# A change to a kernel

A Trainium2 kernel in Tile. Each change is traced through the code before it is run; then its result is given, and at the end why.

## The inputs

From the reference program:

~~~python
D_MODEL = 1024
BATCH = 1
SEQ = 1024
DEPTH = 2
CONV_WIDTH_MIX = D_MODEL // 2
CONV_GROUPS = 8
CONV_K = 3
DIFF_HEADS = 4
DIFF_HEAD_DIM = 64
DIFF_WIDTH = DIFF_HEADS * 2 * DIFF_HEAD_DIM
IN_WIDTH = 3 * CONV_WIDTH_MIX + 3 * DIFF_WIDTH
SPLITS = [CONV_WIDTH_MIX, 2 * CONV_WIDTH_MIX, 3 * CONV_WIDTH_MIX,
          3 * CONV_WIDTH_MIX + DIFF_WIDTH, 3 * CONV_WIDTH_MIX + 2 * DIFF_WIDTH]
Q_BLOCK = 128
ROPE_THETA = 10000.0
SUBLN_EPS = 1e-5
RWKV_HEAD = 64
RWKV_HEADS = D_MODEL // RWKV_HEAD
LORA_DECAY = 64
LORA_AAA = 64
LORA_MV = 32
LORA_GATE = 160
GN_EPS = 64e-5
D_FF = 2816
FFN_CONV_K = 3
DN_ALPHA = (2 * DEPTH) ** 0.25
DN_BETA = (8 * DEPTH) ** -0.25
LN_EPS = 1e-5
N_EVEN = (DEPTH + 1) // 2
N_ODD = DEPTH // 2
kernel_name = 'hybrid_shortconv_diffattn_rwkv7_deepnorm'
~~~

The reference program's inputs, by name, type and shape:

~~~text
x: float32 [1, 1024, 1024]
ev_w_in: float32 [1, 1024, 3072]
ev_conv_w: float32 [1, 3, 512]
ev_lam_q1: float32 [1, 64]
ev_lam_k1: float32 [1, 64]
ev_lam_q2: float32 [1, 64]
ev_lam_k2: float32 [1, 64]
ev_subln_g: float32 [1, 128]
ev_w_out: float32 [1, 1024, 1024]
rw_mix: float32 [1, 6, 1024]
rw_w_r: float32 [1, 1024, 1024]
rw_w_k: float32 [1, 1024, 1024]
rw_w_v: float32 [1, 1024, 1024]
rw_w_o: float32 [1, 1024, 1024]
rw_w0: float32 [1, 1024]
rw_w1: float32 [1, 1024, 64]
rw_w2: float32 [1, 64, 1024]
rw_a0: float32 [1, 1024]
rw_a1: float32 [1, 1024, 64]
rw_a2: float32 [1, 64, 1024]
rw_g1: float32 [1, 1024, 160]
rw_g2: float32 [1, 160, 1024]
rw_k_k: float32 [1, 1024]
rw_k_a: float32 [1, 1024]
rw_r_k: float32 [1, 16, 64]
rw_gn_g: float32 [1, 1024]
rw_gn_b: float32 [1, 1024]
rw_v0: float32 [0, 1024]
rw_v1: float32 [0, 1024, 32]
rw_v2: float32 [0, 32, 1024]
ffn_w_up: float32 [2, 1024, 5632]
ffn_conv_w: float32 [2, 3, 5632]
ffn_conv_b: float32 [2, 5632]
ffn_w_down: float32 [2, 2816, 1024]
ln1_g: float32 [2, 1024]
ln1_b: float32 [2, 1024]
ln2_g: float32 [2, 1024]
ln2_b: float32 [2, 1024]
~~~

## The kernel

This version passes the check below. Parts that the changes do not touch are left out, as marked.

~~~python
import itertools
import math
from contextlib import ExitStack
import numpy as np
import concourse.bass as bass
import concourse.tile as tile
from concourse import mybir
from concourse._compat import with_exitstack
F32 = mybir.dt.float32
F32R = mybir.dt.float32r
AF = mybir.ActivationFunctionType
ALU = mybir.AluOpType
AX = mybir.AxisListType
P = 128
T = 1024
D = 1024
KT = D // P
FF = 2816
NC = FF // P
ALPHA = 4.0 ** 0.25
LN_EPS = 1e-5
GN_EPS = 64e-5
SUB_EPS = 1e-5
LAM_INIT = 0.8 - 0.6 * math.exp(-0.0)
DECAY_C = math.exp(-0.5)
NEG = -1.0e30
AHEAD = 1500
FILL0 = (1, 1, 1, 1, 2, 2, 2, 2)
LOADS = (2, 0, 0, 6)
OPS = (1, 2, 2, 2, 0, 2, 2, 3)
FILL2 = (1, 1, 1, 1, 2, 2, 2, 2)
FILL3 = (3, 2, 1, 0, 0, 0, 0, 0)
_cols = {}
_n = 0
for _name, _w in (
    ("conv", 12), ("subg", 1),
    ("f0w", 132), ("f0b", 44), ("f1w", 132), ("f1b", 44),
    ("mix", 48), ("w0", 8), ("a0", 8), ("kk", 8), ("ka", 8), ("rk", 8), ("gng", 8), ("gnb", 8),
    ("l0g", 8), ("l0b", 8), ("l1g", 8), ("l1b", 8), ("l2g", 8), ("l2b", 8),
):
    _cols[_name] = (_n, _w)
    _n += _w
NPAR = _n
class Kern:
    def __init__(self, ctx, tc, ins, out):
        self.ctx, self.tc, self.nc = ctx, tc, tc.nc
        self.ins, self.out = ins, out
        nc = self.nc
        self.uid = 0
        self.pu = ctx.enter_context(tc.tile_pool(name="pu", bufs=40))
        self.pw = ctx.enter_context(tc.tile_pool(name="pw", bufs=6))
        self.pr = ctx.enter_context(tc.tile_pool(name="pr", bufs=2))
        self.ph = ctx.enter_context(tc.tile_pool(name="ph", bufs=2))
        self.ps = ctx.enter_context(tc.tile_pool(name="ps", bufs=4))
        self.pc = ctx.enter_context(tc.tile_pool(name="pc", bufs=1))
        self.pA = ctx.enter_context(tc.tile_pool(name="pA", bufs=2, space=bass.MemoryType.PSUM))
        self.pB = ctx.enter_context(tc.tile_pool(name="pB", bufs=4, space=bass.MemoryType.PSUM))
        self.pd = ctx.enter_context(tc.tile_pool(name="pd", bufs=1, space=bass.MemoryType.DRAM))
        self.par = self.pc.tile([P, NPAR], F32, name="par")
        self.ident = self.pc.tile([P, P], F32, name="ident")
        self.mhalf = self.pc.tile([P, 16], F32, name="mhalf")
        nc.vector.memset(self.mhalf, -0.5)
    def nm(self, s):
        self.uid += 1
        return f"{s}_{self.uid}"
    def U(self, s="u", dt=F32, shape=(P, 1024)):
        return self.pu.tile(list(shape), dt, tag="u", name=self.nm(s))
    def W(self, s="w", dt=F32R):
        return self.pw.tile([P, 1024], dt, tag="w", name=self.nm(s))
    def RAW(self, s="raw"):
        return self.pr.tile([P, 1024], F32, tag="raw", name=self.nm(s))
    def H(self, s="h"):
        return self.ph.tile([P, 512], F32, tag="h", name=self.nm(s))
    def S(self, w, s="s", tag=None, bufs=None):
        kw = {"bufs": bufs} if bufs else {}
        return self.ps.tile([P, w], F32, tag=tag or f"s{w}", name=self.nm(s), **kw)
    def A(self, s="psA"):
        return self.pA.tile([P, 1024], F32, tag="A", name=self.nm(s))
    def B(self, s="psB"):
        return self.pB.tile([P, 512], F32, tag="B", name=self.nm(s))
    def pc_(self, name, i=0):
        o, w = _cols[name]
        return self.par[:, o + i:o + i + 1]
    def split(self, raw, hi, lo):
        self.nc.scalar.copy(hi, raw)
        self.nc.vector.tensor_sub(lo, raw, hi.bitcast(F32))
    def load_split(self, src, alloc, s="w"):
        raw = self.RAW()
        self.nc.sync.dma_start(raw, src)
        hi, lo = alloc(s + "h", F32R), alloc(s + "l", F32R)
        self.split(raw, hi, lo)
        return hi, lo
    def load_split2(self, src, alloc, s="w", eng=None):
        raw = self.U(s + "r")
        self.nc.sync.dma_start(raw, src)
        hi, lo = alloc(s + "h", F32R), alloc(s + "l", F32R)
        if eng is None:
            self.nc.scalar.copy(hi, raw)
        else:
            eng.tensor_copy(hi, raw)
        self.nc.vector.tensor_sub(lo, raw, hi.bitcast(F32))
        return hi, lo
    def mm3(self, ps, ah, al, bh, bl, first, last):
        nc = self.nc
        nc.tensor.matmul(ps, ah, bh, start=first, stop=False)
        nc.tensor.matmul(ps, ah, bl, start=False, stop=False)
        nc.tensor.matmul(ps, al, bh, start=False, stop=last)
    def split_half(self, src, s="x"):
        t = self.U(s, F32R)
        self.nc.scalar.copy(t[:, :512], src)
        self.nc.vector.tensor_sub(t[:, 512:], src, t[:, :512].bitcast(F32))
        return t
    def col_tile(self, ps, wh, wl, xs, h):
        for kt in range(KT):
            ks = slice(kt * P, kt * P + P)
            x = xs[h][kt]
            self.mm3(ps, wh[:, ks], wl[:, ks], x[:, :512], x[:, 512:], kt == 0, kt == KT - 1)
    def ln_stats(self, r):
        nc = self.nc
        st = self.S(12, "bst")
        for j in range(2):
            nc.vector.bn_stats(st[:, j * 6:j * 6 + 6], r[:, j * 512:j * 512 + 512])
        mv = self.S(2, "mv")
        nc.vector.bn_aggr(mv, st)
        rs = self.S(1, "rstd")
        nc.gpsimd.tensor_scalar(rs, mv[:, 1:2], 1.0, LN_EPS, ALU.mult, ALU.add)
        nc.gpsimd.tensor_tensor(rs, rs, self.mhalf[:, 0:1], op=ALU.pow)
        return mv, rs
    def ln_norm(self, r):
        mv, rs = self.ln_stats(r)
        self.nc.vector.tensor_scalar(r, r, mv[:, 0:1], rs, ALU.subtract, ALU.mult)
        return r
    def bc_row(self, src_row, scale=None):
        t = self.U("bc")
        self.nc.sync.dma_start(t, src_row.broadcast_to([P, D]))
        if scale is not None:
            self.nc.gpsimd.tensor_scalar(t, t, scale, 0.0, ALU.mult, ALU.add)
        return t
    def ln_affine(self, dst, z, gbc, bbc, eng):
        eng.tensor_tensor(dst, z, gbc, op=ALU.mult)
        eng.tensor_tensor(dst, dst, bbc, op=ALU.add)
    def to_channels(self, zs, half, gname, bname, xs=None, xf=None):
        nc = self.nc
        hs = slice(half * 512, half * 512 + 512)
        for kt in range(KT):
# ... lines 146 to 224 left out
        ws = []
        for kt in range(KT):
# ... lines 227 to 242 left out
    def mixer0(self, then):
        nc, ins = self.nc, self.ins
        win = ins["win"]
        load_w = lambda ct: self.load_split(win[ct], self.W, "wi")
        first = [self.load_split2(win[12 + 4 * which], self.W, "wi") for which in range(2)]
        xs = [[], []]
        for kt in range(KT):
# ... lines 250 to 258 left out
        mneg = self.pc.tile([P, P], F32, tag="sq", name="mneg")
        ones = self.pc.tile([P, 1], F32, name="ones")
# ... lines 261 to 264 left out
        subg = self.pc.tile([P, 1], F32, name="subg")
        nc.gpsimd.tensor_scalar(subg, self.pc_("subg"), 1.0 - LAM_INIT, 0.0, ALU.mult, ALU.add)
        lam = self.pc.tile([P, 4], F32, name="lam")
        def make_lam():
            lamt = self.H("lam")
            lamv = lamt[:, 0:256].rearrange("p (a b) -> p a b", b=64)
            nc.sync.dma_start(lamv, ins["lam"].broadcast_to([P, 4, 64]))
            lp = lamt[:, 256:384].rearrange("p (a b) -> p a b", b=64)
            nc.vector.tensor_mul(lp[:, 0, :], lamv[:, 0, :], lamv[:, 1, :])
            nc.vector.tensor_mul(lp[:, 1, :], lamv[:, 2, :], lamv[:, 3, :])
            nc.vector.tensor_reduce(lam[:, 0:2], lp, axis=AX.X, op=ALU.add)
            nc.scalar.activation(lam[:, 0:2], lam[:, 0:2], AF.Exp)
            nc.vector.tensor_sub(lam[:, 2:3], lam[:, 0:1], lam[:, 1:2])
            nc.vector.tensor_scalar(lam[:, 3:4], lam[:, 2:3], 1.0, LAM_INIT, ALU.mult, ALU.add)
        qk, vt = {}, {}
        yb = [None] * 4
        yS = [self.pd.tile([P, T], F32, name=f"yS{i}") for i in range(KT - 1)]
        def proj_half(w, h):
            ps = self.B("pj")
            self.col_tile(ps, w[0], w[1], xs, h)
            return ps
        def evac_qk(f, ps, h, which):
            nc.scalar.activation(f[:, h * 512:h * 512 + 512], ps, AF.Copy, scale=0.125 if which == 0 else 1.0)
        def rope(hd, which, f):
            rot = self.U("qr")
            for b in range(2):
                nc.sync.dma_start(rot[b * 64:b * 64 + 32, :], f[b * 64 + 32:b * 64 + 64, :])
                nc.sync.dma_start(rot[b * 64 + 32:b * 64 + 64, :], f[b * 64:b * 64 + 32, :])
            nc.vector.tensor_mul(f, f, cosT)
            nc.vector.tensor_mul(rot, rot, sinT)
            nc.vector.tensor_add(f, f, rot)
            hi, lo = self.U("qh", F32R), self.U("ql", F32R)
            self.split(f, hi, lo)
            qk[hd, which] = (hi, lo)
        def qk_unit(hd, which):
            w = load_w(12 + which * 4 + hd)
            f = self.U("qf")
            for h in range(2):
                evac_qk(f, proj_half(w, h), h, which)
                if h == 1:
                    rope(hd, which, f)
                yield
# ... lines 307 to 346 left out
        def scores(hd, i):
            L = (i + 1) * P
# ... lines 349 to 400 left out
        def norm_stats(hd, ts):
            sq = self.U("sq")
            v = slice(ts[0] * P, ts[-1] * P + P)
            nc.scalar.activation(sq[:, v], yb[hd][:, v], AF.Square)
            ps = self.B("ss")
            for t in ts:
                nc.tensor.matmul(ps[:, t:t + 1], sq[:, t * P:t * P + P], ones, start=True, stop=True)
            rs = self.S(8, "rs")
            v = slice(ts[0], ts[-1] + 1)
            nc.vector.tensor_scalar(rs[:, v], ps[:, v], 1.0 / P, SUB_EPS, ALU.mult, ALU.add)
            nc.gpsimd.tensor_tensor(rs[:, v], rs[:, v], self.mhalf[:, v], op=ALU.pow)
            return rs
        def norm_apply(hd, ts, rs):
            n = len(ts)
            for h in range(0, n, 4):
                m = min(4, n - h)
                ps = self.B("rb")
                for j in range(m):
                    t = ts[h + j]
                    nc.tensor.transpose(ps[:, j * P:j * P + P], rs[:, t:t + 1].broadcast_to([P, P]), self.ident)
                v = yb[hd][:, ts[h] * P:(ts[h] + m) * P]
                nc.vector.scalar_tensor_tensor(v, v, subg, ps[:, :m * P], ALU.mult, ALU.mult)
        ys = [{}, {}]
        y3 = []
        def operands(h):
            for kt in (0, 1, 2, 4, 5, 6, 3):
                f = self.RAW("yf")
                nc.sync.dma_start(f[:, :512], yS[kt][:, h * 512:h * 512 + 512])
                ys[h][kt] = self.split_half(f[:, :512], "y")
                yield
        def operand3(ts):
            if not y3:
                y3.extend(self.U("y3", F32R) for _ in range(2))
            v = slice(ts[0] * P, ts[-1] * P + P)
            self.split(yb[3][:, v], y3[0][:, v], y3[1][:, v])
        def get(kt, t):
            if kt == KT - 1:
                return tuple(y[:, t * P:t * P + P] for y in y3)
            y, o = ys[t // 4][kt], (t % 4) * P
            return y[:, o:o + P], y[:, 512 + o:512 + o + P]
        def drain(gen, n=1000):
            for _ in range(n):
                if next(gen, self) is self:
                    return
        def seq(*gens):
            for g in gens:
                yield from g
        unit = v_unit(0)
        drain(unit, 1)
        fs = [self.U("qf") for _ in range(2)]
        pss = [[self.B("pj") for _ in range(2)] for _ in range(2)]
        for kt in range(KT):
            ks = slice(kt * P, kt * P + P)
            for h in range(2):
                x = xs[h][kt]
                for which in range(2):
                    wh, wl = first[which]
                    self.mm3(pss[which][h], wh[:, ks], wl[:, ks], x[:, :512], x[:, 512:], kt == 0, kt == KT - 1)
        for which in range(2):
            for h in range(2):
                evac_qk(fs[which], pss[which][h], h, which)
        for which in range(2):
            drain(unit, 1)
# ... lines 464 to 466 left out
        after = then(get)
# ... lines 468 to 471 left out
        def follow(hd, i, p):
# ... lines 473 to 476 left out
            values(hd, qp)
            ts = [2 * qp, 2 * qp + 1] if hd == 3 else list(range(8)) if qp == 3 else None
            if ts:
                rs = norm_stats(hd, ts)
                def apply():
                    norm_apply(hd, ts, rs)
                    if hd == 3:
                        operand3(ts)
                    else:
                        nc.sync.dma_start(yS[4 + hd], yb[hd])
                late.append(apply)
        plan = [FILL0] * 2 + [FILL2, FILL3]
        for hd in range(4):
            for i in range(8):
# ... lines 491 to 498 left out
                if hd == 3:
                    drain(after, LOADS[i] if i < 4 else 4)
                    drain(ops, OPS[i])
        follow(*prev)
# ... lines 503 to 506 left out
    def rwkv(self, xf, then):
        nc, ins = self.nc, self.ins
# ... lines 509 to 511 left out
        der = pc.tile([P, 80], F32, name="der")
        nc.vector.tensor_scalar(der[:, 0:48], par[:, mixo:mixo + 48], -1.0, 1.0, ALU.mult, ALU.add)
        for i, n in enumerate(("w0", "a0", "ka")):
            o = _cols[n][0]
            nc.vector.tensor_scalar(der[:, 48 + 8 * i:56 + 8 * i], par[:, o:o + 8], 0.5, 0.0, ALU.mult, ALU.add)
        nc.vector.tensor_scalar(der[:, 72:80], der[:, 64:72], -1.0, 1.0, ALU.mult, ALU.add)
        onem = lambda i: der[:, i:i + 1]
        hw0, ha0, hka, omk = (lambda c: der[:, 48 + c:49 + c]), (lambda c: der[:, 56 + c:57 + c]), (lambda c: der[:, 64 + c:65 + c]), (lambda c: der[:, 72 + c:73 + c])
        ind = pc.tile([P, 2], F32, name="ind")
        nc.sync.dma_start(ind, ins["ind"])
        blk = pc.tile([P, P], F32, tag="sq", name="blk")
        nc.sync.dma_start(blk, ins["blk"])
        msk = pc.tile([P, P], F32, name="msk")
        nc.sync.dma_start(msk, ins["msk"])
        gc = pc.tile([P, 2, 2, 2, 16], F32, name="gc")
        gateS = [pd.tile([4, P, T], F32, name=f"gateS{i}") for i in range(2)]
        rTS = [pd.tile([P, T], F32, name=f"rTS{i}") for i in range(8)]
        boS = [pd.tile([P, T], F32, name=f"boS{i}") for i in range(8)]
        xfS = [pd.tile([P, T], F32, name=f"xfS{i}") for i in range(8)]
        for kt in range(KT):
            nc.sync.dma_start(xfS[kt], xf[kt])
        bvS = [pd.tile([4, P, T], F32, name=f"bvS{i}") for i in range(2)]
        vS = [pd.tile([8, P, 512], F32, name=f"vS{i}") for i in range(2)]
        aS, rS = ([pd.tile([4, P, T], F32, name=f"{n}S{i}") for i in range(2)] for n in "ar")
        bkS = [pd.tile([4, P, 2 * T], F32, name=f"bkS{i}") for i in range(2)]
        def variant(i, kt, x=None, h=None, eng=None):
            xm = self.U("xm")
            x = xf[kt] if x is None else x
            o, n = (0, T) if h is None else (h * 512, 512)
            nc.scalar.activation(xm[:, :n], x[:, o:o + n], AF.Identity, scale=onem(i * 8 + kt))
            f = 0 if o else 1
            (eng or nc.vector).scalar_tensor_tensor(xm[:, f:n], x[:, o + f - 1:o + n - 1], self.pc_("mix", i * 8 + kt), xm[:, f:n], ALU.mult, ALU.add)
            return xm
        def ahead(items, make, n=2):
            made = []
            for j in range(len(items) + n):
                if j < len(items):
                    made.append(make(items[j]))
                if j >= n:
                    yield items[j - n], made[j - n]
        def split2(src):
            t = self.U("xv", F32R)
            nc.vector.tensor_copy(t[:, :512], src)
            nc.vector.tensor_sub(t[:, 512:], src, t[:, :512].bitcast(F32))
            return t
        def spread(i, src=None):
            xs = [[], []]
            def make(kt):
                x = None
                if src is not None:
                    x = self.U("xf")
                    nc.sync.dma_start(x, src[kt])
                return variant(i, kt, x)
            for kt, xm in ahead(range(KT), make):
                for h in range(2):
                    xs[h].append(split2(xm[:, h * 512:h * 512 + 512]))
                yield
            return xs
        def lora1(steps):
            lws, pss = {}, {}
            for i, js in steps:
                for j in js:
                    lws[j] = self.W("lw", F32)
                    nc.sync.dma_start(lws[j], ins["lo1"][j])
                    pss[j] = [self.B("lo") for _ in range(2)]
            yield
            for kt, xms in ahead(range(KT), lambda kt: [variant(i, kt) for i, _ in steps]):
                for (i, js), xm in zip(steps, xms):
                    for j in js:
                        for h in range(2):
                            nc.tensor.matmul(pss[j][h], lws[j][:, kt * P:kt * P + P], xm[:, h * 512:h * 512 + 512], start=kt == 0, stop=kt == KT - 1)
                yield
            return pss
        hid = self.U("hidlo", F32R)
        whi, ahi = self.U("whi", F32R), self.U("ahi", F32R)
        gfS = [pd.tile([P, T], F32, name=f"gfS{i}") for i in range(2)]
        def loras():
            pss = yield from lora1([(5, (2, 3))])
            for j in (2, 3):
                g = self.U("gf")
                for h in range(2):
                    nc.scalar.activation(g[:, h * 512:h * 512 + 512], pss[j][h], AF.Tanh, scale=0.5)
                nc.vector.tensor_scalar(g, g, 0.5, 0.5, ALU.mult, ALU.add)
                nc.sync.dma_start(gfS[j - 2], g)
            yield
            pss = yield from lora1([(1, (0,)), (4, (1,))])
            th = self.U("th")
            for h in range(2):
                hs = slice(h * 512, h * 512 + 512)
                nc.scalar.activation(th[:, hs], pss[0][h], AF.Tanh)
                nc.scalar.copy(ahi[:, hs], pss[1][h])
                nc.vector.tensor_sub(hid[64:128, hs], pss[1][h][64:128, :], ahi[64:128, hs].bitcast(F32))
            nc.vector.tensor_copy(whi, th)
            nc.vector.tensor_sub(hid[0:64, :], th[0:64, :], whi[0:64, :].bitcast(F32))
        def project(xs, w, evac, by_half=False):
            load = lambda ct: self.load_split(w[ct], self.W, "wp")
            ws = [load(0), load(1)]
            if not isinstance(xs, list):
                xs = drain(xs)
            pss = [self.A("pr") for _ in range(2)]
            steps = [(kt, h) for kt in range(KT) for h in range(2)]
            if by_half:
                steps = [(kt, h) for h in range(2) for kt in range(KT)]
            for n, (kt, h) in enumerate(steps):
                ks = slice(kt * P, kt * P + P)
                x = xs[h][kt]
                for (wh, wl), ps in zip(ws, pss):
                    self.mm3(ps[:, h * 512:h * 512 + 512], wh[:, ks], wl[:, ks], x[:, :512], x[:, 512:], kt == 0, kt == KT - 1)
                if n in (5, 11):
                    yield
            nxt = load(2)
            for ct in range(2):
                evac(ct, pss[ct])
                yield
            for ct in range(2, 8):
                wh, wl = nxt
                ps = self.A("pr")
                for h in range(2):
                    self.col_tile(ps[:, h * 512:h * 512 + 512], wh, wl, xs, h)
                    if h == 0:
                        if ct < 7:
                            nxt = load(ct + 1)
                        yield
                evac(ct, ps)
                yield
        def drain(gen, n=1000):
            for _ in range(n):
                try:
                    next(gen)
                except StopIteration as e:
                    return e.value
        def r_evac(ct, ps):
            f = self.U("rT")
            nc.scalar.copy(f, ps)
            nc.sync.dma_start(rTS[ct], f)
        xs = [[], []]
        for h in range(2):
            for kt, xm in ahead(range(KT), lambda kt: variant(0, kt, h=h)):
                xs[h].append(split2(xm[:, :512]))
        lo = loras()
        kops = spread(2)
        for j, _ in enumerate(project(xs, ins["wr"], r_evac, True)):
            drain(lo, 2)
            if j == 14:
                drain(kops, 2)
        drain(lo)
        def gates():
            gah, gal = self.load_split2(gfS[0], self.U, "ga")
            raw, tmp, gst = self.U("gf2"), self.U("gtmp", F32R), self.U("gst", F32R)
            nc.sync.dma_start(raw, gfS[1])
            nc.vector.tensor_copy(tmp, raw)
            nc.vector.tensor_copy(gst, raw)
            nc.vector.tensor_sub(gst[32:64, :], raw[32:64, :], tmp[32:64, :].bitcast(F32))
            yield
            w2a = self.load_split2(ins["lo2"][2], self.U, "g2")
            raw, w2b, tmp = self.U("g2r"), self.U("g2b", F32R), self.U("g2t", F32R)
            nc.sync.dma_start(raw, ins["lo2"][3])
            nc.scalar.copy(tmp, raw)
            nc.scalar.copy(w2b[0:64, :], raw[0:64, :])
            nc.vector.tensor_sub(w2b[64:96, :], raw[64:96, :], tmp[64:96, :].bitcast(F32))
            yield
            for ct in range(8):
                cs = slice(ct * P, ct * P + P)
                ps = self.A("gt")
                for h in range(2):
                    hs = slice(h * 512, h * 512 + 512)
                    nc.tensor.matmul(ps[:, hs], w2a[0][:, cs], gah[:, hs], start=True, stop=False)
                    nc.tensor.matmul(ps[:, hs], w2a[0][:, cs], gal[:, hs], start=False, stop=False)
                    nc.tensor.matmul(ps[:, hs], w2a[1][:, cs], gah[:, hs], start=False, stop=False)
                    nc.tensor.matmul(ps[:, hs], w2b[0:96, cs], gst[0:96, hs], start=False, stop=True)
                g = self.U("gate")
                nc.scalar.copy(g, ps)
                nc.sync.dma_start(gateS[ct // 4][ct % 4], g)
                yield
        def lora2_w(j, lo_first):
            raw = self.RAW()
            nc.sync.dma_start(raw, ins["lo2"][j])
            st, tmp = self.U("l2s", F32R), self.U("l2t", F32R)
            hi, lo = (slice(64, 128), slice(0, 64)) if lo_first else (slice(0, 64), slice(64, 128))
            nc.scalar.copy(tmp, raw)
            nc.scalar.copy(st[hi, :], raw[hi, :])
            nc.vector.tensor_sub(st[lo, :], raw[lo, :], tmp[lo, :].bitcast(F32))
            return st
        w2s = lora2_w(0, False)
        a2s = lora2_w(1, True)
        cmask = self.U("cmask")
        nc.sync.dma_start(cmask, ins["cmask"].broadcast_to([P, T]))
        ch = lambda ap: ap.rearrange("p (c s) -> p c s", s=64)
        ch2 = lambda ap: ap.rearrange("p (c a s) -> p c a s", a=2, s=64)
        half = lambda h: slice(h * 64, h * 64 + 64)
        def lora2(st, rows, hi, cs):
            pss = []
            for h in range(2):
                hs = slice(h * 512, h * 512 + 512)
                ps = self.B("l2")
                nc.tensor.matmul(ps, st[:, cs], hi[:, hs], start=True, stop=False)
                nc.tensor.matmul(ps, st[rows, cs], hid[rows, hs], start=False, stop=True)
                pss.append(ps)
            return pss
        def k_evac(ct, psk):
            cs = slice(ct * P, ct * P + P)
            kk, sq, kp = self.U("kk"), self.U("sq"), self.U("kp")
            nc.scalar.activation(kk, psk, AF.Identity, scale=self.pc_("kk", ct))
            nc.scalar.activation(sq, kk, AF.Square)
            psa = lora2(a2s, slice(64, 128), ahi, cs)
            ta = self.U("ta")
            for h in range(2):
                nc.scalar.activation(ta[:, h * 512:h * 512 + 512], psa[h], AF.Tanh, scale=0.5, bias=ha0(ct))
            nc.scalar.activation(kp, ta, AF.Identity, scale=hka(ct), bias=omk(ct))
            nc.vector.tensor_mul(kp, kp, psk)
            psw = lora2(w2s, slice(0, 64), whi, cs)
            e1 = self.U("e1")
            e2 = self.U("e2")
            for h in range(2):
                nc.scalar.activation(e1[:, h * 512:h * 512 + 512], psw[h], AF.Tanh, scale=0.5, bias=hw0(ct))
            nc.gpsimd.tensor_scalar(e1, e1, 0.5, 0.5, ALU.mult, ALU.add)
            nc.vector.tensor_tensor_scan(e2, cmask, e1, 0.0, ALU.mult, ALU.add)
            nc.scalar.activation(e1, e2, AF.Exp, scale=-DECAY_C)
            nc.scalar.activation(e2, e2, AF.Exp, scale=DECAY_C)
            for hd in range(2):
                nc.scalar.copy(gc[half(ct % 4 // 2), ct // 4, ct % 2, hd, :], ch(e1)[hd * 64:hd * 64 + 64, :, 63])
            yield
            pss = self.B("ss")
            for t in range(8):
                nc.tensor.matmul(pss[:, 2 * t:2 * t + 2], sq[:, t * P:t * P + P], ind, start=True, stop=True)
            rs = self.S(16, "krs")
            nc.vector.tensor_scalar(rs, pss[:, :16], 1e-24, None, ALU.max)
            nc.gpsimd.tensor_tensor(rs, rs, self.mhalf, op=ALU.pow)
            nc.gpsimd.tensor_scalar(sq.rearrange("p (h o) -> p h o", o=64), rs.rearrange("p (h o) -> p h o", o=1).broadcast_to([P, 16, 64]), 1.0, 0.0, ALU.mult, ALU.add)
            yield
            for h in range(2):
                pt = self.B("kb")
                for j in range(4):
                    t = h * 4 + j
                    nc.tensor.transpose(pt[:, j * P:j * P + P], sq[:, t * P:t * P + P], self.ident)
                hs = slice(h * 512, h * 512 + 512)
                nc.vector.tensor_mul(kk[:, hs], kk[:, hs], pt)
            rT = self.U("rT")
            nc.sync.dma_start(rT, rTS[ct])
            g, j = ct // 4, ct % 4
            nc.vector.scalar_tensor_tensor(ta, ta, 1.0, kk, ALU.add, ALU.mult)
            for h in range(2):
                bk = self.U("bk")
                hs = slice(h * 512, h * 512 + 512)
                bv_ = ch2(bk)
                fb = j // 2
                nc.vector.scalar_tensor_tensor(bv_[:, :, fb, :], ch(ta[:, hs]), 0.5, ch(e2[:, hs]), ALU.mult, ALU.mult)
                nc.gpsimd.tensor_tensor(bv_[:, :, 1 - fb, :], ch(kp[:, hs]), ch(e2[:, hs]), op=ALU.mult)
                nc.sync.dma_start(bkS[g][j, :, h * 1024:h * 1024 + 1024], bk)
            nc.vector.scalar_tensor_tensor(ch(kk)[:, :, 1:], ch(kk)[:, :, 1:], -1.0, ch(e1)[:, :, :63], ALU.mult, ALU.mult)
            nc.vector.tensor_scalar(ch(kk)[:, :, 0], ch(kk)[:, :, 0], -1.0, None, ALU.mult)
            nc.sync.dma_start(aS[g][j], kk)
            nc.vector.scalar_tensor_tensor(kp, kp, self.pc_("rk", ct), rT, ALU.mult, ALU.mult)
            nc.sync.dma_start(boS[ct], kp)
            nc.gpsimd.tensor_tensor(rT, rT, e1, op=ALU.mult)
            nc.sync.dma_start(rS[g][j], rT)
        parts, xv = [], []
        def k_step(ct, psk):
            if ct == 7:
                xv.append(drain(spread(3, xfS)))
            if parts:
                drain(parts[-1])
            parts.append(k_evac(ct, psk))
            drain(parts[-1], 1)
        for j, _ in enumerate(project(kops, ins["wk"], k_step)):
            if j % 2 == 0 and j > 3:
                drain(parts[-1], 1)
        drain(parts[-1])
        bvs = {}
        def load_bv(ct):
            bvs[ct] = self.U("bv")
            nc.sync.dma_start(bvs[ct], boS[ct])
        def v_evac(ct, ps):
            if ct == 0:
                load_bv(0)
            f = self.U("vT")
            nc.scalar.copy(f, ps)
            bv = bvs[ct]
            if ct < 7:
                load_bv(ct + 1)
# ... lines 792 to 799 left out
            for h in range(2):
                hs = slice(h * 512, h * 512 + 512)
                pt = self.B("bo")
                nc.tensor.matmul(pt, blk, bv[:, hs], start=True, stop=True)
                nc.vector.tensor_mul(bv[:, hs], f[:, hs], pt)
            nc.sync.dma_start(bvS[ct // 4][ct % 4], bv)
        ST = pc.tile([P, 2, 256], F32, name="ST")
        nc.gpsimd.memset(ST, 0.0)
        YS = [[pd.tile([P, 1024], F32, name=f"YS{q}_{i}") for i in range(2)] for q in range(4)]
        mbc = [msk[:, j * 64:j * 64 + 64].rearrange("p (o b t) -> p o b t", o=1, b=1).broadcast_to([P, 2, 4, 64]) for j in range(2)]
        Z = [self.W("z", F32) for _ in range(2)]
# ... lines 811 to 813 left out
        def chunk_operands(q, g, s, a):
            bk, z = self.W("bk", F32), Z[turn[0]]
            turn[0] = 1 - turn[0]
            nc.sync.dma_start(bk.rearrange("p (i c) -> p i c", i=2), bkS[g][2 * s:2 * s + 2, :, q * 512:q * 512 + 512].rearrange("i p c -> p i c"))
            zv = z.rearrange("p (i h c) -> p i h c", i=2, h=2)
            for hd in range(2):
                nc.sync.dma_start(zv[half(hd), :, hd, :], (aS, rS)[a][g][2 * s:2 * s + 2, half(hd), q * 256:q * 256 + 256].rearrange("i p c -> p i c"))
            return bk, z.rearrange("p (i h c t) -> p i h c t", i=2, h=2, t=64)
        def chunk_products(bk, zv, i):
            ps = self.B("am")
            for c in range(4):
                nc.tensor.matmul(ps[:, c * P:c * P + P].rearrange("p (h t) -> p h t", h=2), bk[:, i * 512 + c * P:i * 512 + c * P + P], zv[:, i, :, c, :], start=True, stop=True)
            return ps.rearrange("p (c h t) -> p h c t", c=4, h=2)
        def prepare1(q, g, u):
            XS = []
            tD = pd.tile([2, 32, 32, 32], F32, name=self.nm("tD"))
            for s in range(2):
                xs = self.U("xs")
                bk, zv = chunk_operands(q, g, s, 0)
                for i in range(2):
                    pv = chunk_products(bk, zv, i)
                    nc.vector.tensor_mul(xs[:, i * 512:i * 512 + 512].rearrange("p (h c t) -> p h c t", h=2, t=64), pv, mbc[0])
                    if i == 1:
                        xv = xs.rearrange("p (h t) -> p h t", t=64)
                        for b in range(2):
                            nc.sync.dma_start(tD[b, s * 16:s * 16 + 16].rearrange("h s t -> s h t"), xv[s * 64 + b * 32:s * 64 + b * 32 + 32, :, b * 32:b * 32 + 32])
                    yield
                XS.append(xs)
            u["XS"] = XS
            G = self.U("G")
# ... lines 844 to 847 left out
            R = self.W("R", F32)
# ... lines 849 to 863 left out
            tT = pd.tile([2, 32, 16, 2, 32], F32, name=self.nm("tT"))
            tU = pd.tile([32, 32, 32], F32, name=self.nm("tU"))
# ... lines 866 to 870 left out
        def prepare3(q, g, u):
            AR, BKT = [], []
# ... lines 873 to 888 left out
        def prepare2(q, g, u):
            XS, tT, tU = u["XS"], u["tT"], u["tU"]
            TT = self.U("TT")
# ... lines 892 to 919 left out
            XV = []
            RB = self.U("rb")
            for s in range(2):
                pairs = lambda S: S[g][2 * s:2 * s + 2, :, q * 256:q * 256 + 256].rearrange("i (h p) t -> p (i h) t", h=2)
                nc.sync.dma_start(XS[s][half(s), :].rearrange("p (n t) -> p n t", n=4), pairs(aS))
                xv = self.U("xv")
                nc.sync.dma_start(xv[half(1 - s), :].rearrange("p (c v) -> p c v", c=4),
                                  vS[g][2 * q:2 * q + 2, :, s * 256:s * 256 + 256].rearrange("t (a s) v -> s (t a) v", a=2))
                nc.sync.dma_start(RB[half(s), :].rearrange("p (n t) -> p n t", n=4), pairs(rS))
                XV.append(xv)
            u["XV"], u["RB"] = XV, RB
            yield
        hot = lambda: self.tc.high_priority(AHEAD)
        heads = [(n, s, half(s), ((n // 2) * 8 + (n % 2) * 4) * 64, (n // 2) * 512 + (n % 2) * 64) for n in range(4) for s in range(2)]
        def chunks(work, pump):
            ps_ = self.A("sq")
            po_ = self.B("po")
            at = []
            for w, (i, c) in enumerate(work):
                (q, g), u = units[i], U_[i]
                if c == 0:
                    u["O"] = self.U("O")
                    for s in range(2):
                        nc.scalar.copy(u["XV"][s][half(s), 0:256], ST[half(s), g, :])
                at.append((q, g, u, c, ps_[:, w * 512:w * 512 + 512], po_[:, w * 256:w * 256 + 256]))
            xss = []
            with hot():
                for q, g, u, c, ps, po in at:
                    for n, s, F, o, _ in heads:
                        nc.tensor.matmul(ps[F, n * 64:n * 64 + 64], u["XS"][s][:, o + c * 64:o + c * 64 + 64], u["XV"][s][:, c * 256 + n * 64:c * 256 + n * 64 + 64], start=True, stop=True)
                    xs = self.S(256, "xs")
                    nc.scalar.copy(xs, ps[:, 0:256])
                    xss.append(xs)
            for w, (q, g, u, c, ps, po) in enumerate(at):
                for n, s, F, _, _ in heads:
                    nc.tensor.matmul(po[F, n * 64:n * 64 + 64], u["RB"][F, n * 256 + c * 64:n * 256 + c * 64 + 64], u["XV"][s][F, c * 256 + n * 64:c * 256 + n * 64 + 64], start=w == 0 and n == 0, stop=False)
            pump()
            with hot():
                for (q, g, u, c, ps, po), xs in zip(at, xss):
                    for n, s, F, o, _ in heads:
                        nc.tensor.matmul(ps[F, 256 + n * 64:320 + n * 64], u["TT"][F, o + c * 64:o + c * 64 + 64], xs[F, n * 64:n * 64 + 64], start=True, stop=True)
                    for s in range(2):
                        nc.scalar.copy(u["XV"][s][half(s), c * 256:c * 256 + 256], ps[half(s), 256:512])
            pump()
            with hot():
                for q, g, u, c, ps, po in at:
                    if q == 3 and c == 3:
                        continue
                    for n, s, F, _, o in heads:
                        nc.tensor.matmul(ps[F, n * 64:n * 64 + 64], u["BKT"][s][:, o + c * P:o + c * P + 64], u["XV"][s][:, c * 256 + n * 64:c * 256 + n * 64 + 64], start=True, stop=True)
                    sm = self.S(256, "sm")
                    nc.vector.tensor_add(sm, ps[:, 0:256], ST[:, g, :])
                    gv = lambda F: gc[F, g, :, :, 4 * q + c:4 * q + c + 1].rearrange("p a h o -> p (a h) o").broadcast_to([F.stop - F.start, 4, 64])
                    v4 = lambda ap: ap.rearrange("p (n v) -> p n v", v=64)
                    if c < 3:
                        for s in range(2):
                            F = half(s)
                            nc.vector.tensor_tensor(v4(u["XV"][s][F, c * 256 + 256:c * 256 + 512]), v4(sm[F, :]), gv(F), op=ALU.mult)
                    eng = nc.gpsimd if c < 3 else nc.vector
                    eng.tensor_tensor(v4(ST[:, g, :]), v4(sm), gv(slice(0, P)), op=ALU.mult)
            pump()
            for w, (q, g, u, c, ps, po) in enumerate(at):
                for n, s, F, o, _ in heads:
                    nc.tensor.matmul(po[F, n * 64:n * 64 + 64], u["AR"][s][:, o + c * 64:o + c * 64 + 64], u["XV"][s][:, c * 256 + n * 64:c * 256 + n * 64 + 64], start=False, stop=w == len(at) - 1 and n == 3)
            for q, g, u, c, ps, po in at:
                nc.scalar.copy(u["O"][:, c * 256:c * 256 + 256], po)
            pump()
        def finish(q, g, O):
# ... lines 988 to 990 left out
            nc.vector.tensor_scalar(mu, mu, 1.0 / 64, None, ALU.mult)
            bc = lambda t: t.rearrange("p (h o) -> p h o", o=1).broadcast_to([P, 16, 64])
            nc.vector.tensor_tensor(Ov, Ov, bc(mu), op=ALU.subtract)
            yield
            Y = self.W("Y", F32)
            nc.scalar.activation(Y, O, AF.Square)
            vr = self.S(16, "gvr")
            nc.vector.tensor_reduce(vr, Y.rearrange("p (h v) -> p h v", v=64), axis=AX.X, op=ALU.add)
# ... lines 999 to 1001 left out
            bv, gt = self.RAW("bv"), self.RAW("gt")
            for t, src in ((bv, bvS), (gt, gateS)):
                nc.gpsimd.dma_start(t.rearrange("p (i t) -> p i t", i=4), src[g][:, :, q * 256:q * 256 + 256].rearrange("i p t -> p i t"))
            yield
            for i in range(2):
# ... lines 1007 to 1009 left out
                for s in range(2):
                    pr = 2 * s + i
                    kt = 4 * g + pr
                    nc.scalar.activation(Y[:, pr * 256:pr * 256 + 256].rearrange("p (c t) -> p c t", t=64), pt.rearrange("p (c s t) -> p c s t", s=2, t=64)[:, :, s, :],
                                         AF.Identity, scale=self.pc_("gng", kt), bias=self.pc_("gnb", kt))
                yield
            eng = nc.vector if q == 3 else nc.gpsimd
            eng.tensor_tensor(Y, Y, bv, op=ALU.add)
            eng.tensor_tensor(Y, Y, gt, op=ALU.mult)
            nc.gpsimd.dma_start(YS[q][g], Y)
            yield
        units = [(q, g) for q in range(4) for g in range(2)]
        n_u = len(units)
        U_ = [{} for _ in range(n_u)]
        none = iter(())
        p1, p2, p3 = ((lambda i, f=f: f(*units[i], U_[i]) if i < n_u else none) for f in (prepare1, prepare2, prepare3))
        def chain(*gens):
            for gen in gens:
                yield from gen
        pre = chain(p1(0), p1(1), p3(0), p2(0), p1(2))
        vgen = project(xv[0], ins["wv"], v_evac)
        gen = gates()
        for ct in range(8):
            drain(vgen, 1)
            if ct in (5, 6):
                drain(gen, 1)
            drain(pre, 2)
            drain(vgen, 1)
            drain(pre, 2)
        drain(vgen)
        drain(pre)
        hl = {}
        def take(q, g):
            if (q, g) not in hl:
                hl[q, g] = self.load_split2(YS[q][g], self.U, "yh")
            return hl[q, g]
        def get(kt, t):
            h, l = take(t // 2, kt // 4)
            o = (kt % 4) * 256 + (t % 2) * P
            return h[:, o:o + P], l[:, o:o + P]
        after = then(get)
        tail = none
# ... lines 1052 to 1055 left out
        for i in range(n_u + 1):
# ... lines 1057 to 1073 left out
            for h in range(2):
                chunks(([(i - 1, 2 + h)] if i else []) + ([(i, h)] if i < n_u else []), pump)
            drain(tl)
            drain(g2)
            drain(g3)
            drain(g1)
            tail = finish(*units[i - 1], U_[i - 1]["O"]) if i else none
        for _ in range(5):
            drain(tail, 1)
# ... lines 1083 to 1085 left out
def build(tc, ins, out, stop=None):
    with ExitStack() as ctx:
        k = Kern(ctx, tc, ins, out)
        nc = k.nc
        def res_tail(alpha, tail):
            def f(t, r, dh, ps):
                ds_ = slice(dh * 512, dh * 512 + 512)
                nc.vector.scalar_tensor_tensor(r[:, ds_], r[:, ds_], alpha, ps, ALU.mult, ALU.add)
                if dh == 1:
                    tail(t, r)
            return f
        r0 = {}
        x = ins["x"]
        def first_out(get):
            tail, res = k.make_tail("l0g", "l0b", (ins["lng"][0:1, :], ins["lnb"][0:1, :]), "hl")
            yield from k.out_proj(ins["wout"], get, [x[t * P:t * P + P, :] for t in range(8)], res_tail(ALPHA, tail))
            r0.update(res)
# ... lines 1103 to 1112 left out
        r1["spill"] = [k.pd.tile([P, D], F32, name=f"resS{t}") for t in range(8)]
        k.ffn(0, r0["xs"], r0["acc"], tail)
        r2 = {}
        def mix_out(get):
            tail, res = k.make_tail("l2g", "l2b", (ins["lng"][2:3, :], ins["lnb"][2:3, :]), "hl")
            yield from k.out_proj(ins["wo"], get, r1["spill"], res_tail(1.0, tail), in_w=(3, 4), eng=nc.vector)
            r2.update(res)
# ... lines 1120 to 1124 left out
        tail, _ = k.make_tail(None, None, (ins["lng"][3:4, :], ins["lnb"][3:4, :]), "out")
        k.ffn(1, r2["xs"], r2["acc"], tail)
def pack(inputs):
# ... lines 1128 to 1130 left out
    o["x"] = np.ascontiguousarray(x)
    o["xT"] = np.ascontiguousarray(x.T).reshape(KT, P, T)
    def cols(w):
        n = w.shape[1] // P
        return np.ascontiguousarray(w.reshape(KT, P, n, P).transpose(2, 1, 0, 3)).reshape(n, P, KT * P)
    o["win"] = cols(f["ev_w_in"][0])
    o["wout"] = np.ascontiguousarray(f["ev_w_out"][0]).reshape(KT, P, D)
    o["wup"] = np.stack([cols(f["ffn_w_up"][l]) for l in range(2)])
    o["wdn"] = np.ascontiguousarray(f["ffn_w_down"]).reshape(2, NC, P, D)
    for n, s in (("wr", "rw_w_r"), ("wk", "rw_w_k"), ("wv", "rw_w_v")):
        o[n] = cols(f[s][0])
    o["wo"] = np.ascontiguousarray(f["rw_w_o"][0]).reshape(KT, P, D)
    def lo1(w, reps):
        w = np.concatenate([w] * reps, axis=1)
        w = np.concatenate([w, w[:, :P - w.shape[1]]], axis=1) if w.shape[1] < P else w
        return np.ascontiguousarray(w.reshape(KT, P, P).transpose(1, 0, 2)).reshape(P, KT * P)
# ... lines 1147 to 1151 left out
    def put(name, a):
        a = np.asarray(a).reshape(-1, P).T
        c, w = _cols[name]
        assert a.shape[1] == w, (name, a.shape)
        par[:, c:c + w] = a
# ... lines 1157 to 1188 left out
def kernel(**inputs):
    import concourse.bacc as bacc
    from concourse.bass_utils import run_bass_kernel_spmd
    arrays = pack(inputs)
    nc = bacc.Bacc("TRN2", target_bir_lowering=False, num_devices=1)
    ins = {n: nc.dram_tensor(n, a.shape, mybir.dt.from_np(a.dtype), kind="ExternalInput").ap() for n, a in arrays.items()}
    out = nc.dram_tensor("out", (T, D), F32, kind="ExternalOutput").ap()
    with tile.TileContext(nc, schedule_with_timeline_sim=True) as tc:
        build(tc, ins, out)
    r = run_bass_kernel_spmd(nc, [arrays], core_ids=[0])
    return r.results[0]["out"].reshape(1, T, D)
~~~

## The check

Each version is built for the chip and then run in the instruction-level simulator with its race detector on. The run must end, and the outputs must be finite and agree with the reference within bounds. A version can fail by a data race, a semaphore race, a deadlock, NaN or inf, wrong values, a read of memory that it has not written, or a refusal by the build. The simulator fills memory that was never written with NaN and refuses most reads of bytes that still belong to an earlier tile. Tile gives a tile its slot at its first write; tiles of one tag take their slots in the order in which the code first writes them, while other ready work may be reordered; a deadlock over slots is found when the kernel is built.

## Change 1, to the kernel above

~~~diff
--- before.py
+++ after.py
@@ -25,6 +25,7 @@
 DECAY_C = math.exp(-0.5)
 NEG = -1.0e30
 AHEAD = 1500
+LEAD = 2
 FILL0 = (1, 1, 1, 1, 2, 2, 2, 2)
 LOADS = (2, 0, 0, 6)
 OPS = (1, 2, 2, 2, 0, 2, 2, 3)
@@ -554,8 +555,7 @@
             nc.vector.tensor_copy(t[:, :512], src)
             nc.vector.tensor_sub(t[:, 512:], src, t[:, :512].bitcast(F32))
             return t
-        def spread(i, src=None):
-            xs = [[], []]
+        def spread(xs, i, src=None):
             def make(kt):
                 x = None
                 if src is not None:
@@ -566,7 +566,6 @@
                 for h in range(2):
                     xs[h].append(split2(xm[:, h * 512:h * 512 + 512]))
                 yield
-            return xs
         def lora1(steps):
             lws, pss = {}, {}
             for i, js in steps:
@@ -603,37 +602,52 @@
                 nc.vector.tensor_sub(hid[64:128, hs], pss[1][h][64:128, :], ahi[64:128, hs].bitcast(F32))
             nc.vector.tensor_copy(whi, th)
             nc.vector.tensor_sub(hid[0:64, :], th[0:64, :], whi[0:64, :].bitcast(F32))
-        def project(xs, w, evac, by_half=False):
-            load = lambda ct: self.load_split(w[ct], self.W, "wp")
-            ws = [load(0), load(1)]
-            if not isinstance(xs, list):
-                xs = drain(xs)
+        def load_w(w, ct):
+            return self.load_split(w[ct], self.W, "wp")
+        def project(xs, w, evac, by_half=False, ws=None, pair=True):
+            ws = ws or [load_w(w, ct) for ct in range(2)]
+            def step(ps, w, kt, h):
+                ks = slice(kt * P, kt * P + P)
+                x = xs[h][kt]
+                self.mm3(ps[:, h * 512:h * 512 + 512], w[0][:, ks], w[1][:, ks], x[:, :512], x[:, 512:], kt == 0, kt == KT - 1)
             pss = [self.A("pr") for _ in range(2)]
             steps = [(kt, h) for kt in range(KT) for h in range(2)]
             if by_half:
                 steps = [(kt, h) for h in range(2) for kt in range(KT)]
             for n, (kt, h) in enumerate(steps):
-                ks = slice(kt * P, kt * P + P)
-                x = xs[h][kt]
-                for (wh, wl), ps in zip(ws, pss):
-                    self.mm3(ps[:, h * 512:h * 512 + 512], wh[:, ks], wl[:, ks], x[:, :512], x[:, 512:], kt == 0, kt == KT - 1)
+                for wt, ps in zip(ws, pss):
+                    step(ps, wt, kt, h)
                 if n in (5, 11):
-                    yield
-            nxt = load(2)
+                    yield n // 6, "m"
+            nxt = load_w(w, 2)
             for ct in range(2):
                 evac(ct, pss[ct])
-                yield
-            for ct in range(2, 8):
-                wh, wl = nxt
+                yield ct, "e"
+            for ct in range(2, 6 if pair else 8):
+                wt = nxt
                 ps = self.A("pr")
                 for h in range(2):
-                    self.col_tile(ps[:, h * 512:h * 512 + 512], wh, wl, xs, h)
+                    for kt in range(KT):
+                        step(ps, wt, kt, h)
                     if h == 0:
                         if ct < 7:
-                            nxt = load(ct + 1)
-                        yield
+                            nxt = load_w(w, ct + 1)
+                        yield ct, "m"
                 evac(ct, ps)
-                yield
+                yield ct, "e"
+            if pair:
+                ws = [nxt, load_w(w, 7)]
+                pss = [self.A("pr") for _ in range(2)]
+                for n in range(KT + LEAD):
+                    for ps, wt, kt in zip(pss, ws, (n, n - LEAD)):
+                        if 0 <= kt < KT:
+                            for h in range(2):
+                                step(ps, wt, kt, h)
+                    if n == KT - 1:
+                        evac(6, pss[0])
+                    yield n, "t"
+                evac(7, pss[1])
+                yield 7, "e"
         def drain(gen, n=1000):
             for _ in range(n):
                 try:
@@ -649,12 +663,20 @@
             for kt, xm in ahead(range(KT), lambda kt: variant(0, kt, h=h)):
                 xs[h].append(split2(xm[:, :512]))
         lo = loras()
-        kops = spread(2)
-        for j, _ in enumerate(project(xs, ins["wr"], r_evac, True)):
-            drain(lo, 2)
-            if j == 14:
+        xk = [[], []]
+        kops = spread(xk, 2)
+        wks = []
+        for ct, at in project(xs, ins["wr"], r_evac, True):
+            if at != "t":
+                drain(lo, 2)
+            if (ct, at) == (5, "m"):
                 drain(kops, 2)
+            if at == "t" and ct >= LEAD:
+                drain(kops, 1)
+            if at == "t" and ct in (1, KT - 2):
+                wks.append(load_w(ins["wk"], len(wks)))
         drain(lo)
+        drain(kops)
         def gates():
             gah, gal = self.load_split2(gfS[0], self.U, "ga")
             raw, tmp, gst = self.U("gf2"), self.U("gtmp", F32R), self.U("gst", F32R)
@@ -696,6 +718,7 @@
         a2s = lora2_w(1, True)
         cmask = self.U("cmask")
         nc.sync.dma_start(cmask, ins["cmask"].broadcast_to([P, T]))
+        xv, wvs, parts = [[], []], [], {}
         ch = lambda ap: ap.rearrange("p (c s) -> p c s", s=64)
         ch2 = lambda ap: ap.rearrange("p (c a s) -> p c a s", a=2, s=64)
         half = lambda h: slice(h * 64, h * 64 + 64)
@@ -710,21 +733,23 @@
             return pss
         def k_evac(ct, psk):
             cs = slice(ct * P, ct * P + P)
-            kk, sq, kp = self.U("kk"), self.U("sq"), self.U("kp")
-            nc.scalar.activation(kk, psk, AF.Identity, scale=self.pc_("kk", ct))
-            nc.scalar.activation(sq, kk, AF.Square)
+            kp = self.U("kp")
             psa = lora2(a2s, slice(64, 128), ahi, cs)
             ta = self.U("ta")
             for h in range(2):
                 nc.scalar.activation(ta[:, h * 512:h * 512 + 512], psa[h], AF.Tanh, scale=0.5, bias=ha0(ct))
             nc.scalar.activation(kp, ta, AF.Identity, scale=hka(ct), bias=omk(ct))
-            nc.vector.tensor_mul(kp, kp, psk)
             psw = lora2(w2s, slice(0, 64), whi, cs)
             e1 = self.U("e1")
-            e2 = self.U("e2")
             for h in range(2):
                 nc.scalar.activation(e1[:, h * 512:h * 512 + 512], psw[h], AF.Tanh, scale=0.5, bias=hw0(ct))
             nc.gpsimd.tensor_scalar(e1, e1, 0.5, 0.5, ALU.mult, ALU.add)
+            yield
+            psk = psk[0]
+            kk, sq, e2 = self.U("kk"), self.U("sq"), self.U("e2")
+            nc.scalar.activation(kk, psk, AF.Identity, scale=self.pc_("kk", ct))
+            nc.vector.tensor_mul(kp, kp, psk)
+            nc.scalar.activation(sq, kk, AF.Square)
             nc.vector.tensor_tensor_scan(e2, cmask, e1, 0.0, ALU.mult, ALU.add)
             nc.scalar.activation(e1, e2, AF.Exp, scale=-DECAY_C)
             nc.scalar.activation(e2, e2, AF.Exp, scale=DECAY_C)
@@ -746,6 +771,7 @@
                     nc.tensor.transpose(pt[:, j * P:j * P + P], sq[:, t * P:t * P + P], self.ident)
                 hs = slice(h * 512, h * 512 + 512)
                 nc.vector.tensor_mul(kk[:, hs], kk[:, hs], pt)
+            yield
             rT = self.U("rT")
             nc.sync.dma_start(rT, rTS[ct])
             g, j = ct // 4, ct % 4
@@ -765,18 +791,32 @@
             nc.sync.dma_start(boS[ct], kp)
             nc.gpsimd.tensor_tensor(rT, rT, e1, op=ALU.mult)
             nc.sync.dma_start(rS[g][j], rT)
-        parts, xv = [], []
+        def k_pre(ct):
+            psk = []
+            parts[ct] = (psk, k_evac(ct, psk))
+            drain(parts[ct][1], 1)
         def k_step(ct, psk):
-            if ct == 7:
-                xv.append(drain(spread(3, xfS)))
-            if parts:
-                drain(parts[-1])
-            parts.append(k_evac(ct, psk))
-            drain(parts[-1], 1)
-        for j, _ in enumerate(project(kops, ins["wk"], k_step)):
-            if j % 2 == 0 and j > 3:
-                drain(parts[-1], 1)
-        drain(parts[-1])
+            parts[ct][0].append(psk)
+            drain(parts[ct][1], 1)
+            if ct and ct != 6:
+                drain(parts[ct - 1][1])
+        vops = spread(xv, 3, xfS)
+        for ct, at in project(xk, ins["wk"], k_step, ws=wks):
+            if at == "m":
+                k_pre(ct)
+                if ct > 1:
+                    drain(parts[ct - 1][1], 1)
+            if at == "t":
+                if ct == 0:
+                    drain(parts[5][1], 1)
+                if ct == 2:
+                    drain(parts[5][1])
+                if ct in (3, 5):
+                    k_pre((ct + 9) // 2)
+                if ct >= LEAD:
+                    drain(vops, 1)
+                if ct in (1, KT - 2):
+                    wvs.append(load_w(ins["wv"], len(wvs)))
         bvs = {}
         def load_bv(ct):
             bvs[ct] = self.U("bv")
@@ -1026,17 +1066,17 @@
         def chain(*gens):
             for gen in gens:
                 yield from gen
+        drain(vops)
         pre = chain(p1(0), p1(1), p3(0), p2(0), p1(2))
-        vgen = project(xv[0], ins["wv"], v_evac)
+        vgen = project(xv, ins["wv"], v_evac, ws=wvs, pair=False)
         gen = gates()
-        for ct in range(8):
-            drain(vgen, 1)
-            if ct in (5, 6):
+        for ct, at in vgen:
+            if at == "m" and ct < 2:
+                for j in (6, 7):
+                    drain(parts[j][1], 1)
+            if at == "m" and ct in (5, 6):
                 drain(gen, 1)
             drain(pre, 2)
-            drain(vgen, 1)
-            drain(pre, 2)
-        drain(vgen)
         drain(pre)
         hl = {}
         def take(q, g):
~~~

### Trace

Step 1, the hunks in order.
- `LEAD = 2` is a new constant.
- `spread(xs, i, src)` fills a caller's list instead of returning one (tag u).
- `project` takes `ws` and `pair`, and yields `(ct, at)`. With `pair` it computes column tiles 6 and 7 in ten staggered trips (tags w, raw, A).
- The wr loop fills `xk` through `kops` and preloads `wks`.
- `xv, wvs, parts` are created after `cmask`.
- `k_evac` has a part before `psk`, with a yield after it, and another new yield after the `kb` transposes.
- `k_pre`, `k_step` and the wk loop drive those generators; `vops` and `wvs` are filled in the tail.
- The wv section drains `vops`, runs `project(xv, ..., pair=False)`, and resumes parts 6 and 7 from its loop.

Step 2, `spread` as `kops`. `ahead` with n=2 gives eight yields. The drains are 2 at `(5, "m")`, then one at each "t" with ct 2 to 9, then `drain(kops)`. `split2` appends in kt order, h 0 then h 1. All 16 entries of `xk` exist before the wk loop. Nothing is missing.

Step 3, the wr tail. Trip n=0 runs tile 6 at kt 0; n=2 runs tile 6 at kt 2 and tile 7 at kt 0; n=7 runs 7 and 5, followed by `evac(6, pss[0])`; n=9 runs only tile 7 at kt 7. Both accumulations get kt 0 as start and kt 7 as last. They sit in different A tiles of 4 KiB, each half in its own bank, so one group's start bit does not clear the other's: the Trainium skill's PSUM page limits the clear to one 2 KiB bank. Accumulation is sound.

Step 4, could the w tag (6 slots) lock? Tiles 6 and 7 hold four. `load_w` at n=1 takes two more. The one at n=6 wants the slots of tile 6's weights, whose last matmul is traced at n=7. Does that matmul need the new load? It reads `ws[0]` and `xs[h][7]`, neither of which depends on it. Tile may take that ready work ahead, so no cycle closes through the printed lines.

Step 5, `loras`. It needs 9 nexts for the first `lora1`, one for the yield after the gates, 9 for the second, and a last to finish: 20. Non-"t" yields before the tail are 2+2+8=12, at 2 each 24. `whi`, `ahi` and `hid` are written before `k_pre(0)`. Also, `w2s`, `a2s`, `cmask` are loaded before the wk loop. These operands have writers.

Step 6, u slots (40). Near `(5, "m")` of wr the printed holders are `xs` 16, `hid`/`whi`/`ahi` 3, `xk` 4 and `xm` about 2, besides `xf`, whose allocation is in left-out lines. The full total cannot be formed. In the tail each pair of new `xk` tiles follows the last use of a pair of `xs`: at n=2, tile 7 has consumed kt 0. The growth is matched.

Step 7, count the segments of `k_evac`. The yields now are:
- after `nc.gpsimd.tensor_scalar(e1, e1, 0.5, ...)`, ending S1;
- after the `gc` copies, ending S2;
- after the `sq` broadcast, ending S3;
- after `nc.vector.tensor_mul(kk[:, hs], kk[:, hs], pt)`, ending S4.
S5 follows. It holds `rT` and the writes to `bkS[g][j]`, `aS[g][j]`, `boS[ct]` and `rS[g][j]`. Four yields make five segments.

Step 8, run the wk loop. `(0,"m")`: `k_pre(0)` runs S1. `(1,"m")`: `k_pre(1)`. `evac(0)`: `k_step(0)` runs S2 of 0. `evac(1)`: S2 of 1, then `drain(parts[0][1])` finishes 0. `(2,"m")`: S1 of 2, S3 of 1. `evac(2)`: S2 of 2, rest of 1. Tiles 3, 4 and 5 go likewise. `psk[0]` is read only in S2, after `parts[ct][0].append(psk)`, so the list is never empty there.

Step 9, its tail. n=0: S3 of 5. n=1: wv weights 0. n=2: S4 and S5 of 5. n=3: `(3 + 9) // 2` = 6, S1 of 6. n=5: `k_pre(7)`. n=6: wv weights 1. n=7: `k_step(6)` runs S2 of 6, and `ct != 6` skips the drain. Then `evac(7)`: `k_step(7)` runs S2 of 7 and, since 7 passes `if ct and ct != 6`, finishes part 6. The yield `(7, "e")` triggers nothing. Part 7 is left with S3, S4 and S5. The old closing `drain(parts[-1])` is removed.

Step 10, who finishes part 7? The only later printed drain is
`if at == "m" and ct < 2: for j in (6, 7): drain(parts[j][1], 1)`.
With `pair=False` the "m" yields are n=5 as `(0,"m")`, n=11 as `(1,"m")`, and then ct 2 to 7. The condition holds twice. `drain(gen, 1)` calls `next` once, so part 7 gets S3 and S4. Part 6 is already exhausted and its calls return at once. S5 of column tile 7 is never traced.

Step 11, is there another route? `parts` is a new dict in this change, and the other hunks contain no drain on key 7. Part of `v_evac` is left out, but those lines are unchanged. Its printed lines only call `load_bv`. Nothing seen runs S5.

Step 12, who reads those bytes? For ct 7, g=1 and j=3, so `boS[7]`, `bkS[1][3]`, `aS[1][3]` and `rS[1][3]` have no writer.
- `v_evac(6)` runs `load_bv(7)`: `nc.sync.dma_start(bvs[ct], boS[ct])`. The whole tile `boS[7]` was never written.
- `p1(1)` is unit (0, 1). Its `chunk_operands` with s=1 reads `bkS[1][2:4]` and `(aS, rS)[0][1][2:4]`, index 3 included.
Reordering cannot help, as the instructions do not exist. Every schedule has the reads without the writes.

Step 13, the rest. `xv` is complete: eight drains in the tail and `drain(vops)`, with sources in `xfS` written earlier. `wvs` has two entries. PSUM A: psk 6 and 7 are both consumed in S2 before wv allocates. In S1, GpSimd touches `e1` in SBUF, not PSUM, so it is legal. These close.

Step 14, weighing. The w-slot preload and the staggered pair hold up on the printed lines. The certain fault is the missing fifth segment of `k_evac(7)`, met as a read of DRAM tiles that were never written. If that read were let through, NaN would follow from the fill through `bv` and the chunk products, so E is the near alternative. The forecast is a failure by a read of unwritten memory.

Verdict before the run: it reads memory that it has not written, or goes out of bounds (chance of passing: 3 in 100).

### Result

The version produced NaN or inf.

~~~text
NonfiniteError: aS1_8686 has 16384 nan elements, 50%
~~~

## Trying a fix

Steps 9 to 12 found it. The message's aS1 is aS[1]: half of a two-tile read is NaN, 16384 = 64 * 256 elements, matching unwritten index 3. Part 7's fifth segment must be traced before p1(1); the wv loop's second visit is early enough.

~~~diff
--- before.py
+++ after.py
@@ -1074,5 +1074,5 @@
             if at == "m" and ct < 2:
                 for j in (6, 7):
-                    drain(parts[j][1], 1)
+                    drain(parts[j][1], 1 + ct)
             if at == "m" and ct in (5, 6):
                 drain(gen, 1)
~~~

Part 7 now runs its third segment at (0, "m") and its fourth and fifth at (1, "m"), before p1(1) reads group 1 and before load_bv(7); part 6 is already exhausted. The fifth segment adds rT and two bk tiles to about 23 known u holders, below 40. The build already accepted the preloads, so the remaining risk is a later fault that the NaN hid, or a slot order changed by the new instructions. Chance of passing: 88 in 100.

The patched version passed the check.

The run confirms that resuming part 7 through its last segment cures the fault under this check; the patched version was not run on a chip. The change's staggering stays; for tile 7 segments four and five run without other work traced between them. "must be traced before p1(1)" is too strict: `chunk_operands` first needs group 1's index 3 at s=1. A full drain of `parts[7][1]` after the wk loop is another place to mend, not tested here.

## Why change 1 failed

The deciding rule comes from the code: a generator's instructions exist only if it is resumed that far, and no schedule can supply instructions that were never traced. In the kernel before the change, the closing `drain(parts[-1])` finished tile 7, whatever its number of `yield`s. A chip would be harmed too, since it would compute with whatever those DRAM bytes held. The chip case is not run.

The trace in hindsight. The trace's cause was right, but its verdict named the wrong first symptom. Steps 7, 9 and 10 decided it: five segments, four resumptions of part 7. Step 14 is false in its forecast of "a failure by a read of unwritten memory": the result was reported as `NonfiniteError`, which the step ranked as the near alternative. The message names the NaN in `aS1`, an input of the chunk products, and not in `bv` or in a product. Step 11 is false in "Its printed lines only call `load_bv`": the printed lines of `v_evac` also copy `ps`, multiply and store `bvS`. None of them resumes part 7, so its conclusion stands.

Recounted and true: 20 nexts for `loras` against 24 given, two "m" drains for part 7, and index 3 in the s=1 read. The patched version, which differs by one `drain` count, settles the doubts of steps 4 and 6 on w and u slots under this check. Steps 6 and 11 leaned partly on left-out lines, in the `xf` allocation and in `v_evac`.

To carry over. When a generator is resumed by a fixed number of `next` calls and no full drain closes it, count its segments as the yields it executes plus one, and count the resumptions of every item, the last ones above all. An unfinished generator here surfaces as NaN only where a float32 DRAM tile that it should have written is read all the same.
